# Hybrid attention and retention block with convolutional gated feed-forward, float32

A Trainium2 kernel in Tile, and a series of changes to it. Each change is traced through the code, then its result is given.

The first part forms attention and retention heads, mixes them and adds the output projection into the residual tiles `H`. The up projection then runs over 22 values of `ft`: `ft` 0 uses `plain_mm`, and each later `ft` uses seven block products (`PROD` against `TOKS`), every operand split into a high and a low part and every product given two of eight PSUM banks in turn. `up_w` and `prep` load and split weight tiles a few products ahead, DVE adds the products into `at` and `bt`, and the `conv` steps queued in `pend` filter, gate and store them to `ud`. The last part reloads `ud` with the down weights through `down_w`, accumulates in PSUM, normalises and stores the output. Inside `tc.manual_schedule(engines=ENG)` PE, DVE, ACT and Pool keep code order, while semaphores and tile slots are derived from the recorded reads and writes.

## The inputs

The reference program's inputs, by name, type and shape:

~~~text
x: float32 [1, 1024, 1024]
meta_tokens: float32 [16, 1024]
attn_norm_g: float32 [1, 1024]
w_in: float32 [1, 1024, 3080]
fox_forget_b: float32 [1, 8]
ret_norm_g: float32 [1, 512]
w_out: float32 [1, 1024, 1024]
ffn_norm_g: float32 [1, 1024]
w_up: float32 [1, 1024, 5632]
conv_w: float32 [1, 3, 2816]
conv_b: float32 [1, 2816]
w_down: float32 [1, 2816, 1024]
final_norm_g: float32 [1024]
~~~

## The kernel

This version passes the check below. Parts that the changes do not touch are left out, as marked.

~~~python
from contextlib import ExitStack, nullcontext
import numpy as np
import concourse.bass as bass
import concourse.tile as tile
from concourse import mybir
from concourse.bass import bass_isa
from concourse._compat import with_exitstack
F32 = mybir.dt.float32
F32R = mybir.dt.float32r
AF = mybir.ActivationFunctionType
ALU = mybir.AluOpType
PSUM = bass.MemoryType.PSUM
DRAM = bass.MemoryType.DRAM
P = 128
NM = 16
NF = 1024
NT = NM + NF
Q0 = 14
NQ = NT - Q0
KT = 8
NH_R = 4
NH_F = 8
NFT = 22
EPS = 1e-6
NEG = -1e30
CH_Q = [(0, 342), (342, 342), (684, 342)]
CX_T = [(0, 272), (272, 256), (528, 256), (784, 256)]
CX_Q = [(0, 258), (258, 256), (514, 256), (770, 256)]
TT = [(0, NM)] + [(NM + P * j, P) for j in range(8)]
KTILES = [(P * j, min(P, NT - P * j)) for j in range(9)]
S_AG, S_FG, S_LG, S_RG = 0, 8, 16, 24
S_CW, S_CB, S_FB, S_END = 28, 94, 116, 124
FX = {}
# ... lines 34 to 41 left out
RVW = [520, 512]
CHUNKS = [(14, 242), (256, 256), (512, 256), (768, 272)]
CW = 272
XG = [0, NM + 256, NM+512, NM+768, NT]
XT = [0, 3, 5, 7, 9]
RVE = "dve"
GL = [0, 0, 1, 1]
W1 = [1, 1, 1, 1, 1, 1, 1, 1]
XB = 4
RV = 3
LW = [[max(0, q + n - max(q, P * j)) for j in range(9) if P * j < q + n] for q, n in CHUNKS]
GRP = 2
RA, SR = 3, (6, 7, 9, 10)
NATIVE = (2, 3)
NA = 6
NB_ = 0
RB = 2
AHEAD = 1
ND = CHUNKS[3][0] - Q0
GP = 3
WARM = 9
WAB = 2
W0P = 3
NM_ = 2
SCALE = [[], [], [0, 1], [4, 5]]
SC6 = 1
SCP = 0
FIN = 1
FCH = [(0, 512), (512, 256), (768, 256)]
SU, SPR = 3, 6
NW = 514
AHEAD_W = 5
HALF = (258, 256)
PROD = ("A11", "S1", "S2", "S3", "S4", "A12", "A22")
TOKS = ("B11", "T1", "T2", "T3", "B22", "B21", "T4")
@with_exitstack
def tile_hymba_block(ctx, tc, xt, xn, wrv0, wrv1, wft, wout, wup, wdn, small, cst, rope, dtab, out):
    nc = tc.nc
    act, dve, pool, pe, sp = nc.scalar, nc.vector, nc.gpsimd, nc.tensor, nc.sync
    def f(t):
        return t.bitcast(F32)
    def mk(es, name, bufs=1, **kw):
        return es.enter_context(tc.tile_pool(name=name, bufs=bufs, reuse_waits="tile", **kw))
    cp = mk(ctx, "const")
    dr = ctx.enter_context(tc.tile_pool(name="dram", bufs=1, space=DRAM))
# ... lines 87 to 91 left out
    mix_d = [dr.tile([P, NQ], F32, name=f"mix{k}") for k in range(KT)]
    def bank(pl):
        n = names[id(pl)]
        return pl.tile([P, 512], F32, tag=n, name=n)
    sm = cp.tile([P, S_END], F32, name="sm")
    idf = cp.tile([P, P], F32, name="idf")
    idr = cp.tile([P, P], F32R, name="idr")
    ones = cp.tile([P, 1], F32, name="ones")
    epsc = cp.tile([P, 1], F32, name="epsc")
    msk = cp.tile([P, P], F32R, name="msk")
    c_d = dr.tile([3, 9 * NH_F * P], F32, name="c_d")
    rts = [cp.tile([P, 9], F32, name=f"rts{i}") for i in range(len(XG) - 1)]
    r9 = cp.tile([P, 9], F32, name="r9")
    rT = cp.tile([9, P], F32, name="rT")
    def split(hi, lo, src, eng_lo):
        act.copy(hi, src)
        eng_lo.tensor_tensor(lo, src, f(hi), op=ALU.subtract)
# ... lines 109 to 111 left out
    def xbuf(ci, name):
        return xp.tile([P, KT * 272 if ci == 0 else 2 * NQ], F32R, tag="x0" if ci == 0 else "xc", name=name,
                       bufs=2 if ci == 0 else 6)
    xc = [[xbuf(ci, f"x{e}{ci}")[:, :KT * (b - a)].rearrange("p (k n) -> p k n", k=KT) for e in "hl"]
          for ci, (a, b) in enumerate(zip(XG, XG[1:]))]
    def X(e, k, a, n):
        ci = max(i for i in range(4) if XG[i] <= a)
        return xc[ci][e][:, k, a - XG[ci]:a - XG[ci] + n]
    wb = ExitStack()
    wf = mk(wb, "wf", 2)
    rb = wf.tile([P, NT], F32, name="rb", bufs=1)
    wge = ExitStack()
    wg = mk(wge, "wg", 2)
    def stage(nm, dt=F32):
        return sp_.tile([P, NT], dt, tag="st", name=nm)
    def load_ft(name, eng_lo, after=None):
        off = FX[name]
        hs, ls = [], []
        for half in range(2):
            raw = wf.tile([P, 512], F32, tag="raw", name="f_raw", bufs=RB)
            with tc.issue_after(after.ins) if after is not None else nullcontext():
                sp.dma_start(raw, wft[:, off + half * 512:off + (half + 1) * 512])
            h = wg.tile([P, 4, P], F32R, tag="fh", name="f_hi")
            l = wg.tile([P, 4, P], F32R, tag="fl", name="f_lo")
# ... lines 136 to 139 left out
    def proj_t(unit, chunks, t0):
        hs, ls = unit
        pss = []
        for a, n in chunks:
# ... lines 144 to 149 left out
            yield pss[-1], (a, n)
    def proj_n(wt, k, ps, t0, c0, w):
        w_h, w_l = wt[k]
        x_h, x_l = X(0, k, t0, P), X(1, k, t0, P)
        pe.matmul(ps[:, :w], lhsT=x_h, rhs=w_h[:, c0:c0 + w], start=(k == 0), stop=False)
        pe.matmul(ps[:, :w], lhsT=x_h, rhs=w_l[:, c0:c0 + w], start=False, stop=False)
        pe.matmul(ps[:, :w], lhsT=x_l, rhs=w_h[:, c0:c0 + w], start=False, stop=(k == KT - 1))
    def load_rv(p, wr, pool_, k):
        w = RVW[p]
        raw = pool_.tile([P, 520], F32, tag="raw", name="rv_raw", bufs=RV)
        sp.dma_start(raw[:, :w], (wrv0, wrv1)[p][:, k * w:(k + 1) * w])
        h = wr.tile([P, 520], F32R, tag="rh", name="rv_hi", bufs=8)
        l = wr.tile([P, 520], F32R, tag="rl", name="rv_lo", bufs=8)
        split(h[:, :w], l[:, :w], raw[:, :w], (dve if RVE == "dve" or (RVE == "mix" and k % 2) else pool) if p == 0 else (dve, pool)[W1[k]])
        return h, l
    def forget_gates(bb, z):
        n = 9 * NH_F
        zf = z.rearrange("p a b -> p (a b)")
        t1, t2, t3, t4 = [bb.tile([P, n], F32, tag=f"fg{i}", name=f"fg{i}") for i in range(4)]
# ... lines 169 to 181 left out
        tri = bb.tile([P, 2 * P], F32, tag="tri", name="tri")
# ... lines 183 to 186 left out
        cs = bb.tile([P, n], F32, tag="fg3", name="cs")
        cp_ = bb.tile([P, n], F32, tag="fg1", name="cp")
# ... lines 189 to 195 left out
        ct = bb.tile([P, 2 * P], F32, tag="tri", name="ct")
        for i in range(3):
            c_ = bb.tile([P, n], F32R, tag="fg0", name="cpc")
# ... lines 199 to 205 left out
    sq_d = [dr.tile([P, NQ], F32, name=f"sq{s}") for s in range(2)]
    def head_sum(h, rs_, sq, c_):
        pool.partition_all_reduce(rs_, sq, P, bass_isa.ReduceOp.add)
        sp.dma_start(ro_d[h][:, c_], rs_[0:1, :])
    def retention(p, wt, ps_first):
        rw = RVW[p] - 256
        ots = [gp.tile([P, NQ], F32, tag="g", name="ot") for _ in range(2)]
        dts = []
        for s in range(2):
            dt = bk.tile([P, 514], F32, tag="dt", name="dt", bufs=2)
            sp.dma_start(dt, dtab[2 * p + s])
            dts.append(dt)
        rss = [bb.tile([P, P], F32, tag="rs", name="rs", bufs=2) for _ in range(2)]
        r2s = [None, None]
        if p == 0:
            z = bk.tile([P, 9, NH_F], F32, tag="z", name="z")
            pool.memset(z, 200.0)
        ev = [0]
        for b in range(4):
# ... lines 225 to 231 left out
            for j in js:
                t0, r = TT[j]
                tb = bk.tile([P, 384], F32, tag="ropet", name="ropet", bufs=3)
# ... lines 235 to 241 left out
                y = bk.tile([P, 4, 2, 32], F32, tag="ry", name="ry", bufs=2)
# ... lines 243 to 248 left out
                t1 = bk.tile([P, 4, 2, 32], F32, tag="rt1", name="rt1", bufs=2)
                t2 = bk.tile([P, 4, 2, 32], F32, tag="rt2", name="rt2", bufs=2)
# ... lines 251 to 255 left out
                nq = bk.tile([P, 384], F32R, tag="nq", name="nq", bufs=4)
                nk = bk.tile([P, 4, 64], F32R, tag="nk", name="nk", bufs=5)
# ... lines 258 to 265 left out
            for nm in ("ka", "qa", "ql", "kb", "qb"):
                if nm != "ql":
                    ops[nm] = bk.tile([P, CW], F32R, tag=nm, name=nm, bufs=2)
                def src(j, r):
                    nkf = nks[j].rearrange("p a b -> p (a b)")
                    return {"ka": nkf[:r, 0:P], "kb": nkf[:r, P:256], "qa": nqs[j][:r, 0:P],
                            "qb": nqs[j][:r, P:256], "ql": nqs[j][:r, 256:384]}[nm]
# ... lines 273 to 284 left out
            for j in js:
# ... lines 286 to 292 left out
                vn = bk.tile([P, 2, 2, P], F32R, tag="vn", name="vn", bufs=5)
# ... lines 294 to 299 left out
            for s in range(2):
# ... lines 301 to 305 left out
                for (j, q_) in keys:
# ... lines 307 to 312 left out
                    sf = bb.tile([P, 258], F32, tag="sf", name="sf", bufs=2)
                    sh = bb.tile([P, 258], F32R, tag="sh", name="sh", bufs=3)
                    sl = bb.tile([P, 258], F32R, tag="sl", name="sl", bufs=3)
# ... lines 316 to 336 left out
                if b < 3:
# ... lines 338 to 343 left out
                    R = rss[s]
                    tmp = bb.tile([P, P], F32, tag="rtmp", name="rtmp", bufs=1)
# ... lines 346 to 353 left out
                    r2 = bb.tile([P, P], F32R, tag=f"r2{s}", name="r2", bufs=2)
# ... lines 355 to 359 left out
        def fin():
            for s in range(2):
                h = 2 * p + s
                sq = bb.tile([P, NQ], F32, tag="rsq", name="rsq") if p == 0 else stage("rsq")[:, :NQ]
# ... lines 364 to 377 left out
    qz = [[bk.tile([P, CW], F32R, name=f"qz{i}{s}") for s in range(2)] for i in range(2)]
# ... lines 379 to 381 left out
    warm = cp.tile([P, 1], F32, name="warm")
# ... lines 383 to 385 left out
    XW = max(b - a for a, b in zip(XG, XG[1:]))
    lx = []
    wt0 = []
    zt = xsp.tile([P, 640], F32R, name="zt")
# ... lines 390 to 399 left out
    def load_x(k, gi):
        c0, c1 = XG[gi], XG[gi + 1]
        n = c1 - c0
        xs = xsp.tile([P, XW], F32, tag="xs", name="xs", bufs=XB)[:, :n]
        lx.append(sp.dma_start(xs, xt[:, k * NT + c0:k * NT + c1]))
        if gi == 0:
            wt0.append(load_rv(0, wr, xsp, k))
        g = sm[:, S_AG + k:S_AG + k + 1]
        act.activation(xc[gi][0][:, k, :], xs, AF.Copy, scale=g)
        dve.scalar_tensor_tensor(xc[gi][1][:, k, :], xs, g, f(xc[gi][0])[:, k, :], op0=ALU.mult, op1=ALU.subtract)
    def rt_cols(gi):
        tiles = TT[XT[gi]:XT[gi + 1]]
        n = len(tiles)
        r_ = rts[gi][:, XT[gi]:XT[gi] + n]
        for i, (t0, r) in enumerate(tiles):
            xr = xsp.tile([P, 1024], F32, tag="xr", name="xr", bufs=2)
            lx.append(sp.dma_start(xr[:r], xn[t0:t0 + r, :]))
            act.activation(xr[:r], xr[:r], AF.Square, accum_out=r_[:r, i:i + 1])
        act.activation(r_, r_, AF.Sqrt, bias=epsc, scale=1.0 / 1024)
        dve.reciprocal(r_, r_)
# ... lines 420 to 438 left out
    ro_d = [dr.tile([1, NQ], F32, name=f"ro{h}") for h in range(4)]
    def norms():
        for i, r in enumerate(rts):
            dve.tensor_copy(r9[:, XT[i]:XT[i + 1]], r[:, XT[i]:XT[i + 1]])
        rb_d = dr.tile([1, NT], F32, name="rb_d")
        ps = bank(pv)
        pe.transpose(ps[:9, :P], r9, idf)
        act.copy(rT, ps[:9, :P])
        sp.dma_start(rb_d[:, 0:NM], rT[0:1, 0:NM])
        sp.dma_start(rb_d[:, NM:].rearrange("o (j p) -> (o j) p", p=P), rT[1:9, :])
        sp.dma_start(rb, rb_d.to_broadcast([P, NT]))
# ... lines 450 to 452 left out
    mixg_d = [dr.tile([P, NQ], F32, name=f"mixg{h}") for h in range(7)]
    def gate(h, gt, o, late=False):
        for ps, (a, n) in proj_t(load_ft(f"rg{h}", (dve, pool)[GL[h]], lx[-1] if h == 0 else None), CX_Q, Q0):
            dve.tensor_tensor(gt[:, a:a + n], ps, rb[:, Q0 + a:Q0 + a + n], op=ALU.mult)
        act.activation(gt, gt, AF.Silu)
        if late:
            sp.dma_start(o, ro_d[h].to_broadcast([P, NQ]))
            dve.tensor_tensor(gt, gt, o, op=ALU.mult)
            sp.dma_start(o, mix_d[h])
        dve.scalar_tensor_tensor(gt, gt, sm[:, S_RG + h:S_RG + h + 1], o, op0=ALU.mult, op1=ALU.mult)
        sp.dma_start(mixg_d[h] if late else mix_d[h], gt)
    EARLY = 6
    units_w = ["fq0", "fk0", "fv0", "fq1", "fk1", "fv1", "rg2", "fq2", "fk2", "fv2", "rg3", "fq3", "fk3", "fv3"] + [f"wo{d}" for d in range(KT)]
    raws, wts, qst, kst = {}, {}, {}, {}
    def w_dma(u):
        if u < len(units_w):
            nm = units_w[u]
            src = wout[int(nm[2])] if nm[:2] == "wo" else wft[:, FX[nm]:FX[nm] + KT * P]
            raws[u] = []
            for hf in range(2):
                n = (NA - 4) * P if nm[:2] == "wo" and int(nm[2]) < EARLY and hf else 512
                raw = wf.tile([P, 512], F32, tag="raw", name="f_raw", bufs=RB)
                sp.dma_start(raw[:, :n], src[:, hf * 512:hf * 512 + n])
                raws[u].append((raw, n // P))
# ... lines 477 to 496 left out
    HS = (slice(0, 64), slice(64, P))
    m7 = []
    k1, kB, q1, qB, qm = [[fp.tile([P, NT], F32R, name=f"{n}{s}") for s in range(2)]
# ... lines 500 to 507 left out
    vaH = [(fq, fp)[i].tile([P, 9, 3, 64], F32R, name=f"vaH{i}") for i in range(2)]
    vaL = [(fq, fp)[i].tile([P, 9, 3, 64], F32R, name=f"vaL{i}") for i in range(2)]
# ... lines 510 to 512 left out
    mxs = [fp.tile([P, 9, 3], F32, name=f"mx{i}") for i in range(2)]
    for t in mxs:
        pool.memset(t, NEG)
    rs_d = [dr.tile([1, NQ], F32, name=f"rs{i}") for i in range(2)]
    md = [dr.tile([2, 9 * P], F32, name=f"md{i}") for i in range(2)]
    def w_split(u):
        if u < len(units_w):
            wts[u] = []
            for raw, n in raws.pop(u):
                h = wg.tile([P, 4, P], F32R, tag="fh", name="f_hi")
                l = wg.tile([P, 4, P], F32R, tag="fl", name="f_lo")
                split(h[:, :n], l[:, :n], raw.rearrange("p (a b) -> p a b", b=P)[:, :n], dve)
                wts[u].append((h, l))
    def v_tiles(vst, p, g0, g1):
        T = bank(pT)
# ... lines 528 to 540 left out
        def step1():
            dve.tensor_tensor(gt, gt, o, op=ALU.mult)
            sp.dma_start(o, mix_d[h])
        def step2():
            dve.scalar_tensor_tensor(gt, gt, sm[:, S_RG + h:S_RG + h + 1], o, op0=ALU.mult, op1=ALU.mult)
            sp.dma_start(mixg_d[h], gt)
        return [lambda: None, step1, lambda: None, step2]
    VT = ((0, 2), (2, 4), (4, 6), (6, 9))
    mt = {}
    def dense():
        late, c = [], 0
        def add(*x):
            nonlocal c
            if not late:
                c = 0
            late.extend(x)
        def tick():
            nonlocal c
            c += 1
            if late and c >= late[0][0]:
                late.pop(0)[1]()
                c = 0
        for u, nm in enumerate(units_w):
# ... lines 564 to 569 left out
            if kind in ("fq", "fk"):
                st = fq.tile([P, NT], F32, tag=kind, name=kind)
# ... lines 572 to 608 left out
    def prep_k(h):
        p, s = divmod(h, 2)
        h_, o_ = HS[s], HS[1 - s]
        prep_c(h)
        act.copy(kB[s][h_], kst[p][h_])
        dve.tensor_tensor(k1[s][o_], kst[p][h_], f(kB[s])[h_], op=ALU.subtract)
        dup[0] = sp.dma_start(f(k1[s])[h_], f(kB[s])[h_])
    def prep_c(h):
        s = h % 2
        o = 64 - 64 * s
        cd = c_d.rearrange("i (j h p) -> i j h p", h=NH_F, p=P)
        sp.dma_start(f(kB[s])[o:o + 3, 0:NM], cd[:, 0, h, 0:NM])
        sp.dma_start(f(kB[s])[o:o + 3, NM:].rearrange("i (j p) -> i j p", p=P), cd[:, 1:9, h, :])
    def prep_q(h):
        p, s = divmod(h, 2)
        h_, o_ = HS[s], HS[1 - s]
        c = slice(Q0, NT)
        act.copy(q1[s][h_, c], qst[p][h_, c])
        sp.dma_start(f(qm[s])[h_, c], f(q1[s])[h_, c])
        dve.tensor_tensor(qB[s][h_, c], qst[p][h_, c], f(q1[s])[h_, c], op=ALU.subtract)
        dup[0] = sp.dma_start(f(q1[s])[o_, c], f(q1[s])[h_, c])
# ... lines 630 to 642 left out
    def max_end(h):
        s = h % 2
        mf = fp.tile([P, 9], F32, tag="mf", name="mf", bufs=2)
        dve.tensor_reduce(mf, mxs[s], axis=mybir.AxisListType.X, op=ALU.max)
        m2 = fp.tile([P, 2, 9], F32R, tag="m2", name="m2", bufs=2)
        dve.tensor_scalar(m2[:, 0, :], mf, -1.0, None, op0=ALU.mult)
        dve.scalar_tensor_tensor(m2[:, 1, :], mf, -1.0, f(m2)[:, 0, :], op0=ALU.mult, op1=ALU.subtract)
        return m2
    def max_rows(h, m2):
        s = h % 2
        T = bank(pT)
        pe.transpose(T[:18, :P], f(m2).rearrange("p a b -> p (a b)"), idf)
        mr = fp.tile([18, P], F32, tag="mr", name="mr", bufs=1)
        act.copy(mr, T[:18, :P])
        sp.dma_start(md[s].rearrange("i (j p) -> (i j) p", p=P), mr)
        o = 64 - 64 * s + 3
        sp.dma_start(f(qB[s])[o:o + 2, Q0:P], md[s][:, 0:P - Q0])
        dup[0] = sp.dma_start(f(qB[s])[o:o + 2, P:NT], md[s][:, P:NT])
# ... lines 661 to 677 left out
    NU = len(units) // NH_F
    pt, po_ = {}, {}
    def part_s(t):
# ... lines 681 to 683 left out
        pf = fp.tile([P, 512], F32, tag="pf", name="pf", bufs=3)
        P2 = fp.tile([P, 2, 512], F32R, tag="P2", name="P2", bufs=4)
# ... lines 686 to 704 left out
    def part_d(t):
        P2, pf, spans = pt[t]
        for r, a, b in spans:
            dve.tensor_tensor(P2[:r, 1, a:b], pf[:r, a:b], f(P2)[:r, 0, a:b], op=ALU.subtract)
    o_t = {}
    def part_v(t):
# ... lines 711 to 729 left out
        if h not in o_t:
            o_t[h] = fp.tile([P, NQ], F32, tag="o", name="o", bufs=2)
# ... lines 732 to 740 left out
        if ci == 3:
            row = 64 - 64 * s
            sp.dma_start(rs_d[s], o[row:row + 1, :])
            sr = fp.tile([P, 9], F32, tag="sr", name="sr", bufs=2)
            sp.dma_start(sr[:114], rs_d[s].rearrange("o (p c) -> (o p) c", c=9))
            o_t[h] = (o, sr)
    def norm1(h):
        s = h % 2
        o, sr = o_t[h]
        dve.reciprocal(sr[:114], sr[:114])
        sp.dma_start(rs_d[s].rearrange("o (p c) -> (o p) c", c=9), sr[:114])
        rc = stage("rc")[:, :NQ] if wA[0] is None else wA[0].tile([P, NQ], F32, tag="rc", name="rc", bufs=1)
        sp.dma_start(rc[HS[s]], rs_d[s].to_broadcast([64, NQ]))
        o_t[h] = (o, rc)
# ... lines 755 to 765 left out
    def head_rstds():
        t = fp.tile([P, NQ], F32, tag="o", name="rst", bufs=2)[:114, :36]
        for h in range(4):
            sp.dma_start(t[:, 9 * h:9 * h + 9], ro_d[h].rearrange("o (p c) -> (o p) c", c=9))
        act.activation(t, t, AF.Sqrt, bias=epsc[:114], scale=1.0 / P)
        dve.reciprocal(t, t)
        for h in range(4):
            sp.dma_start(ro_d[h].rearrange("o (p c) -> (o p) c", c=9), t[:, 9 * h:9 * h + 9])
# ... lines 774 to 783 left out
    def load_m(k, m):
        raw = f(m)[:, 1, :]
        with tc.issue_after(dup[0].ins):
            sp.dma_start(raw, mixg_d[k])
    def split_m(k):
        m = mt[k]
        split(m[:, 0, :], m[:, 1, :], f(m)[:, 1, :], pool if k < NA else dve)
    hres = [dr.tile([P, NQ], F32, name=f"hres{d}") for d in range(EARLY)]
    hst = {}
    def h_load(d):
        if d < EARLY:
            hst[d] = stage("hst")[:, :NQ] if wA[0] is None else wA[0].tile([P, NQ], F32, tag="hst", name="hst", bufs=3)
            sp.dma_start(hst[d], xt[:, d * NT + Q0:(d + 1) * NT])
    def fill(u0):
# ... lines 798 to 831 left out
        w_split(u0 + EARLY + 1)
    wA, wb_done = [None], [False]
    ENG = {mybir.EngineType.PE, mybir.EngineType.DVE, mybir.EngineType.Activation, mybir.EngineType.Pool}
    LAG = 3
    so = ExitStack()
    dn = dense()
    done = [0]
    def run(upto):
        while done[0] < upto:
            c = next(dn, 0)
            if c == 0:
                done[0] = 1 << 60
            done[0] += c
    U = KT * 9 * 160
    V = U
    F = EARLY * 9 * NA * 160
    END = 11 * U + 3 * U + F + 2400
    g0 = 3 * U + U // 2
    GOAL = [g0 + (END - g0) * h // 8 for h in range(8)] + [1 << 50]
# ... lines 851 to 854 left out
    SPLIT = (4, 4, 5, 5, 6, 7, 8, 8, 9)
    with tc.manual_schedule(engines=ENG):
        for s_ in range(2):
            rs_ = fp.tile([P, NQ], F32, tag="o", name="rss", bufs=2)
            head_sum(2 + s_, rs_, sqs[s_], slice(0, NQ))
        for x in range(6):
            t = f(fp.tile([P, 2, 512], F32R, tag="P2", name="sqp", bufs=4))
# ... lines 862 to 878 left out
        run(GOAL[0])
        for t in range(len(units) + LAG):
            h, at = divmod(t, NU)
            if h < 7:
# ... lines 883 to 888 left out
            if h == 0 and at - 2 in SR:
                srow.pop(0)()
            if h == 0 and at in SR:
                srow.append(scale_rows(*divmod(SR.index(at), 2)))
            if h == 6 and at == 4:
                fqs.close()
                wA[0] = mk(fqs, "wA", side="right")
            if h == 6 and at == 4:
                m7 += [mt[7][:, 0, :], mt[7][:, 1, :]]
            if h == 6 and at == 12:
                load_m(6, mt[6])
            if h == 7 and at == 4:
                split_m(6)
            if t < len(units):
                part_s(t)
            if 0 <= t - 1 < len(units):
                part_d(t - 1)
            if 0 < h and at == 6:
                norm1(h - 1)
            if 0 < h and at == 10:
                norm2(h - 1)
            if t < len(units):
                if h < 7:
                    if at == 0 and h > 0:
# ... lines 913 to 925 left out
        run(1 << 50)
    fqs.close()
    fa.close()
    ef.close()
    pj = mk(ctx, "psj", 3, space=PSUM)
    pq = mk(ctx, "psq", 3, space=PSUM)
    pv = mk(ctx, "psv", 2, space=PSUM)
    names.update({id(pj): "psj", id(pq): "psq", id(pv): "psv"})
    ring8 = [0]
    def nbank():
        ring8[0] += 1
        return bank((pj, pj, pj, pq, pq, pq, pv, pv)[(ring8[0] - 1) % 8])
    hr_ = mk(ctx, "hr", 4, side="right")
    def big(g, name, dt=F32):
        return hr_.tile([P, 2 * NW], dt, tag="H" + g, name=name)
    H = [big("ab"[d // 4], f"H{d}") for d in range(KT)]
    fh = ExitStack()
    hp = mk(fh, "hp", 16, side="right")
    wo = mk(fh, "wo", side="right")
    def quad(pool_, name):
        return pool_.tile([P, 2, NW], F32R, tag="c", name=name)
    acc2 = stage("acc2")[:, :NQ]
    ORD = (6, 0, 1, 7, 2, 3, 4, 5)
    EB = [d for d in ORD if d < EARLY]
    CK = (KT - NA) * P
# ... lines 951 to 953 left out
    hd = [dr.tile([P, NQ], F32, name=f"hd{d}") for d in range(KT)]
    ud = [dr.tile([P, NF], F32, name=f"ud{i}") for i in range(NFT)]
    def load_w(d):
        raw = wo.tile([P, CK], F32, tag="eraw", name="wo_raw", bufs=2)
        sp.dma_start(raw, wout[d][:, NA * P:])
        wh = wo.tile([P, HALF[0]], F32R, tag="eh", name="wo_h", bufs=4)[:, :CK]
        wl = wo.tile([P, HALF[0]], F32R, tag="el", name="wo_l", bufs=4)[:, :CK]
        split(wh, wl, raw, pool)
        return wh, wl
    def rest_mm(di, d, w):
        pss = [bank(pj if di % 2 == 0 else pq) for _ in CH_Q]
# ... lines 965 to 975 left out
    def rest_h(d, pss):
        for ps, (a, n) in zip(pss, CH_Q):
            dve.tensor_tensor(H[d][:, a:a + n], ps[:, :n], H[d][:, a:a + n], op=ALU.add)
        for n in range(2):
            act.activation(hss[d][n][:, 0, :], H[d][:, n * NW:(n + 1) * NW], AF.Copy, scale=sm[:, S_FG + d:S_FG + d + 1])
        sp.dma_start(hd[d], H[d][:, :NQ])
    def rest_l(d):
        for n in range(2):
            dve.scalar_tensor_tensor(hss[d][n][:, 1, :], H[d][:, n * NW:(n + 1) * NW], sm[:, S_FG + d:S_FG + d + 1],
                                     f(hss[d][n])[:, 0, :], op0=ALU.mult, op1=ALU.subtract)
    def rest_s(d, di):
        if d == ORD[0]:
            act.activation(acc2, H[d][:, :NQ], AF.Square)
        else:
            sq = (stage("sq3") if di < 3 else fw.tile([P, 2 * NW], F32, tag="fa", name="sq3", bufs=3))[:, :NQ]
            act.activation(sq, H[d][:, :NQ], AF.Square)
            dve.tensor_tensor(acc2, acc2, sq, op=ALU.add)
    ws, tags, occ = {}, {"b": [], "w": []}, []
    def w_tile(ft, name):
        n = len(occ) - 4
        tg = "b" if ft > 2 and n % 2 else "w"
        occ.append(tags[tg][-4] if len(tags[tg]) >= 4 else -9)
        tags[tg].append(n)
        ws[ft, name] = (big("b", name, F32R)[:, :1024].rearrange("p (e n) -> p e n", e=2) if tg == "b"
                        else wu.tile([P, 2, 512], F32R, tag="wp", name=name, bufs=4))
        return ws[ft, name]
    def w_slot(n):
        tg = "b" if n >= 14 and n % 2 else "w"
        return tags[tg][-4] if len(tags[tg]) >= 4 else -9
    def up_w():
        for ft in range(NFT):
            raws_ = []
            for kh in range(2):
                raw = big("a", "u_raw")[:, :1024] if ft > 2 else wu.tile([P, 1024], F32, tag="raw", name="u_raw", bufs=2)
                sp.dma_start(raw, wup[ft, :, kh * 1024:(kh + 1) * 1024])
                raws_.append(raw)
            A11, A21, A12, A22 = (raws_[kh][:, ab * 512:(ab + 1) * 512] for kh, ab in ((0, 0), (0, 1), (1, 0), (1, 1)))
            def put(name, src_):
                t = w_tile(ft, name)
                split(t[:, 0, :], t[:, 1, :], src_, pool)
            if ft == 0:
                for n_, s_ in (("A11", A11), ("A12", A12), ("A21", A21), ("A22", A22)):
                    put(n_, s_)
                    yield
                continue
            put("A11", A11)
            yield
            s3 = fw.tile([P, 512], F32, tag="s3", name="s3", bufs=1)
            pool.tensor_tensor(s3, A11, A21, op=ALU.subtract)
            pool.tensor_tensor(A21, A21, A22, op=ALU.add)
            put("S1", A21)
            yield
            pool.tensor_tensor(A21, A21, A11, op=ALU.subtract)
            put("S2", A21)
            yield
            put("S3", s3)
            yield
            pool.tensor_tensor(A21, A12, A21, op=ALU.subtract)
            put("S4", A21)
            yield
            put("A12", A12)
            yield
            put("A22", A22)
            yield
    wgen = up_w()
    def prep(g):
        while len(occ) - 4 < 7 * (NFT - 1) and len(occ) - 4 - g <= AHEAD_W and w_slot(len(occ) - 4) < g:
            next(wgen)
    def wk(w, k):
        return (w[:, e, (k % 4) * P:(k % 4 + 1) * P] for e in range(2))
    def plain_mm(ab, k, ki, pss, chunks):
        w_h, w_l = wk(ws[0, f"A{ab + 1}{k // 4 + 1}"], k)
        for i, (w_, hl) in enumerate(((w_h, 0), (w_h, 1), (w_l, 0))):
            for ps, (n, a, b) in zip(pss, chunks):
                pe.matmul(ps[:, :b - a], lhsT=w_, rhs=hss[k][n][:, hl, a:b],
                          start=(ki == 0 and i == 0), stop=(ki == KT - 1 and i == 2))
    def prod(w, toks, pss):
        for k in range(4):
            w_h, w_l = wk(w, k)
            for i, (w_, hl) in enumerate(((w_h, 0), (w_h, 1), (w_l, 0))):
                for j, ps in enumerate(pss):
                    a = j * HALF[0]
                    pe.matmul(ps[:, :HALF[j]], lhsT=w_, rhs=toks[k][:, hl, a:a + HALF[j]],
                              start=(k == 0 and i == 0), stop=(k == 3 and i == 2))
    def conv(ft, at, bt):
        cw = [sm[:, S_CW + 22 * i + ft:S_CW + 22 * i + ft + 1] for i in range(3)]
        ca = fw.tile([P, 2 * NW], F32, tag="fa", name="ca", bufs=3)[:, :NF]
        def c0():
            act.activation(ca, at[:, 0:NF], AF.Copy, scale=cw[0])
        def c1():
            dve.scalar_tensor_tensor(ca, at[:, 1:1 + NF], cw[1], ca, op0=ALU.mult, op1=ALU.add)
            dve.scalar_tensor_tensor(ca, at[:, 2:2 + NF], cw[2], ca, op0=ALU.mult, op1=ALU.add)
        def c2():
            act.activation(ca, ca, AF.Silu, bias=sm[:, S_CB + ft:S_CB + ft + 1])
        def c3():
            dve.tensor_tensor(bt, bt, ca, op=ALU.mult)
            sp.dma_start(ud[ft], bt)
        return [c0, c1, c2, lambda: None, c3]
    def down_w(ft, hf, i):
        if i == 0:
            wr_, ur = (wu.tile([P, 1024], F32, tag="raw", name=n, bufs=2) for n in ("d_raw", "u_raw2"))
        elif i == 1:
            wr_, ur = (big("a", n)[:, :1024] for n in ("d_raw", "u_raw2"))
        else:
            wr_ = eq.tile([P, 1024], F32, tag="draw", name="d_raw")
            ur = eq.tile([P, 512], F32, tag="uraw", name="u_raw2")
        ur = ur[:, :512]
        sp.dma_start(wr_, wdn[ft])
        sp.dma_start(ur, ud[ft][:, hf * 512:hf * 512 + 512])
        if i > 1:
            wh, wl, u = (eq.tile([P, 1024], F32R, tag=n, name=n, bufs=3) for n in ("d_hi", "d_lo", "u"))
        else:
            wh, wl, u = (big(g, n, F32R)[:, :1024] for g, n in zip(("bbb", "baa")[i], ("d_hi", "d_lo", "u")))
        u = u.rearrange("p (e n) -> p e n", e=2)
        split(wh, wl, wr_, dve)
        split(u[:, 0, :], u[:, 1, :], ur, dve)
        return u, wh, wl
    toks = {}
    ew = {}
    with tc.manual_schedule(engines=ENG):
# ... lines 1096 to 1101 left out
        for di, d in enumerate(ORD):
            pss = rest_mm(di, d, ew.pop(d) if d < EARLY else wts[units_w.index(f"wo{d}")])
            rest_h(d, pss)
            if di:
# ... lines 1106 to 1110 left out
            if d == 7:
                wb.close()
                wu = mk(fh, "wu", side="right")
            if di in (4, 5):
                next(wgen)
                next(wgen)
        rest_l(ORD[-1])
        wa.close()
        fw = mk(fh, "fw", side="right")
        hqs = ExitStack()
        hq = mk(hqs, "hq", 12)
        on = fw.tile([P, P], F32, name="on")
        pool.memset(on, 1.0)
        for di, d in enumerate(ORD):
# ... lines 1125 to 1130 left out
        at0 = fw.tile([P, 2 * NW], F32, tag="fa", name="at", bufs=3)
# ... lines 1132 to 1136 left out
        fr2 = fw.tile([P, 9], F32, name="fr2")
# ... lines 1138 to 1143 left out
        for j, (t0, r) in enumerate(tts):
            dgs2.append(fw.tile([P, P], F32, tag="dg2", name="dg2", bufs=3))
            if j % 2:
                act.activation(dgs2[j][:r, :r], idf[:r, :r], AF.Copy, scale=fr2[:r, j:j + 1])
            else:
                dve.tensor_scalar(dgs2[j][:r, :r], idf[:r, :r], fr2[:r, j:j + 1], None, op0=ALU.mult)
        for ki, k in enumerate(ORD):
            if ki == 4:
# ... lines 1152 to 1161 left out
        def q_(n, k):
            r, c = divmod(n, 2)
            return H[k + 4 * r][:, c * NW:(c + 1) * NW]
        n_c = [0]
        def tok(name, k, src_):
            t = quad(hq if n_c[0] < 12 else hp, name)
            n_c[0] += 1
            toks.setdefault(name, []).append(t)
            split(t[:, 0, :], t[:, 1, :], src_, dve)
        def toks_of(name):
            for k in range(4):
                if name == "T1":
                    dve.tensor_tensor(q_(0, k), q_(1, k), q_(0, k), op=ALU.subtract)
                elif name == "T2":
                    dve.tensor_tensor(q_(0, k), q_(3, k), q_(0, k), op=ALU.subtract)
                elif name == "T3":
                    dve.tensor_tensor(q_(1, k), q_(3, k), q_(1, k), op=ALU.subtract)
                elif name == "T4":
                    dve.tensor_tensor(q_(0, k), q_(2, k), q_(0, k), op=ALU.subtract)
                tok(name, k, q_({"B22": 3, "B21": 2, "T3": 1}.get(name, 0), k))
        toks_of("B11")
        next(wgen)
        toks_of("T1")
        for ps, a in zip(pb, (0, 512)):
            act.copy(bt0[:, a:a + 512], ps)
# ... lines 1187 to 1190 left out
        next(wgen)
        toks_of("T2")
        next(wgen)
        pend = conv(0, at0, bt0)
        pend.pop(0)()
        st = {}
        for ft in range(1, NFT):
            e_ = {n: [f(wo.tile([P, HALF[0]], F32R, tag=tg, name=n, bufs=4)) for _ in range(2)]
                  for n, tg in (("p1", "eh"), ("u2", "eh"), ("v", "el"), ("u3", "el"))}
            at = fw.tile([P, 2 * NW], F32, tag="fa", name="at", bufs=3)
            bt = stage("bt")[:, :NF]
            for s_, (wn, tn) in enumerate(zip(PROD, TOKS)):
                ps = [nbank() for _ in range(2)]
                if s_ < 2:
                    p5 = ps
                prod(ws.pop((ft, wn)), toks[tn], ps)
                if ft > 1:
                    prep(7 * (ft - 1) + s_)
                if ft == NFT - 1 and s_ in (4, 5):
                    st[s_ - 4] = down_w(s_ - 4, 0, s_ - 4)
                if s_ == 0:
                    for j in range(2):
                        act.copy(e_["p1"][j][:, :HALF[j]], ps[j][:, :HALF[j]])
                if ft == 1 and s_ < 2:
                    toks_of(TOKS[s_ + 3])
                    prep(s_)
                for j in range(2):
                    n = HALF[j]
                    m = n - 2 * j
                    for o, x, y in (
# ... lines 1221 to 1225 left out
                            ((at[:, j * 258:j * 258 + n], ps[j][:, :n], e_["p1"][j][:, :n]),),
                            ((bt[:, j * 256:j * 256 + 256], ps[j][:, 2 - 2 * j:258 - 2 * j], e_["u3"][j][:, 2 - 2 * j:258 - 2 * j]),))[s_]:
                        dve.tensor_tensor(o, x, y, op=ALU.add)
                if ft == 1 and s_ > 1:
                    if s_ + 3 < 7:
                        toks_of(TOKS[s_ + 3])
                    prep(s_)
                if pend and (ft > 1 or s_ > 3):
                    pend.pop(0)()
                if ft == NFT - 1 and s_ == 2:
                    hqs.close()
                    eq = mk(ctx, "eq", 2)
            pend = pend + conv(ft, at, bt)
            pend.pop(0)()
        for g in pend:
            g()
    fh.close()
    es = mk(ctx, "es", 2, side="right")
    acs, prs, prb, fos, fr, left, late = {}, {}, {}, {}, {}, {}, {}
    def down_mm(ps, st, n, c0, d, first, stop):
        u, wh, wl = st
        w_h, w_l = wh[:, d * P:(d + 1) * P], wl[:, d * P:(d + 1) * P]
        pe.matmul(ps, lhsT=w_h, rhs=u[:, 0, c0:c0 + n], start=first, stop=False)
        pe.matmul(ps, lhsT=w_h, rhs=u[:, 1, c0:c0 + n], start=False, stop=False)
        pe.matmul(ps, lhsT=w_l, rhs=u[:, 0, c0:c0 + n], start=False, stop=stop)
    def down_h(ps, c0, n, d):
        hsl = H[d][:, 2 + c0:2 + c0 + n]
        dve.tensor_tensor(hsl, hsl, ps, op=ALU.add)
    def square(ci, d):
        c0, n = FCH[ci]
        hsl = H[d][:, 2 + c0:2 + c0 + n]
        x = ci, d // 4
        if d % 4 == 0:
            acs[x] = es.tile([P, 512], F32, tag="ac", name="ac3", bufs=4)[:, :n]
            act.activation(acs[x], hsl, AF.Square)
        else:
            sq = es.tile([P, 512], F32, tag="sq4", name="sq4", bufs=4)[:, :n]
# ... lines 1263 to 1269 left out
    def late_add(t):
        if divmod(t, 8) in late:
            x = acs[t // 8, 1]
            dve.tensor_tensor(x, x, late.pop(divmod(t, 8)), op=ALU.add)
    def sums(ci):
        m = FCH[ci][1] // P
        parts = [acs[ci, 0], acs[ci, 1]] + [late[x] for x in sorted(late) if x[0] == ci]
        fr[ci] = es.tile([P, 4], F32, tag="fr", name="fr", bufs=3)[:, :m]
        pss = [bank(pj) for _ in range(m if ci == 2 else 1)]
        if ci == 2:
            cols = [ps[:, :1] for ps in pss]
            todo = [(e, j) for e in range(len(parts)) for j in range(m)]
        else:
            cols = [pss[0][:, j:j + 1] for j in range(m)]
            todo = [(e, j) for j in range(m) for e in range(len(parts))]
        for e, j in todo:
            pe.matmul(cols[j], lhsT=parts[e][:, j * P:(j + 1) * P], rhs=ones, start=(e == 0), stop=(e == len(parts) - 1))
        for i, ps in enumerate(pss):
            w_ = m // len(pss)
            act.activation(fr[ci][:, i * w_:(i + 1) * w_], ps[:, :w_], AF.Sqrt, bias=epsc, scale=1.0 / 1024)
    def spread(ci):
        dve.reciprocal(fr[ci], fr[ci])
        n = FCH[ci][1]
        prs[ci] = bank(pv)[:, :n]
        dgs = []
        for j in range(n // P):
            dgs.append(es.tile([P, P], F32, tag="dg", name="dg", bufs=4))
            if ci == 2 and j == 0:
                dve.tensor_scalar(dgs[-1], idf, fr[ci][:, j:j + 1], None, op0=ALU.mult)
            else:
                act.activation(dgs[-1], idf, AF.Copy, scale=fr[ci][:, j:j + 1])
        return dgs
    def spread_mm(ci, dgs):
        for j, dg in enumerate(dgs):
            pe.matmul(prs[ci][:, j * P:(j + 1) * P], lhsT=on2, rhs=dg, start=True, stop=True)
    def fo_tile(ci, d):
        n = FCH[ci][1]
        m = 512 // n
        if (ci, d // m) not in fos:
            fos[ci, d // m] = es.tile([P, m, n], F32, tag=f"fo{n}", name="fo", bufs=8)
        return fos[ci, d // m][:, d % m, :]
    def fo_store(ci, d):
        c0, n = FCH[ci]
        m = 512 // n
        b = d // m
        left[ci, b] = left.get((ci, b), m) - 1
        if not left[ci, b]:
            sp.dma_start(out[b * m * P:(b + 1) * m * P, c0:c0 + n].rearrange("(a p) n -> p a n", p=P), fos[ci, b])
    def fo_dve(ci, d):
        c0, n = FCH[ci]
        dve.scalar_tensor_tensor(fo_tile(ci, d), H[d][:, 2 + c0:2 + c0 + n], sm[:, S_LG + d:S_LG + d + 1], prs[ci],
                                 op0=ALU.mult, op1=ALU.mult)
        fo_store(ci, d)
    def fo_act(ci, d):
        c0, n = FCH[ci]
        if ci not in prb:
            prb[ci] = es.tile([P, 512], F32, tag="prs", name="prs")[:, :n]
            act.copy(prb[ci], prs[ci])
        act.activation(fo_tile(ci, d), H[d][:, 2 + c0:2 + c0 + n], AF.Copy, scale=sm[:, S_LG + d:S_LG + d + 1])
    def fo_pool(ci, d):
        ot = fo_tile(ci, d)
        pool.tensor_tensor(ot, ot, prb[ci], op=ALU.mult)
        fo_store(ci, d)
    with tc.manual_schedule(engines=ENG):
        on2 = es.tile([P, P], F32, name="on2", bufs=1)
        pool.memset(on2, 1.0)
        seq = [(hf, ft) for hf in range(2) for ft in range(NFT)]
        H = [None] * KT
        ac0 = None
        P0 = [nbank() for _ in range(KT)]
        for i, (hf, ft) in enumerate(seq):
            if i + 2 < len(seq):
                st[i + 2] = down_w(seq[i + 2][1], seq[i + 2][0], i + 2)
            if i == 3:
                H = [big("ab"[d // 4], f"H{d}") for d in range(KT)]
                for d in range(KT):
                    sp.dma_start(H[d][:, :NQ], hd[d])
            if hf == 0:
                for d in range(KT):
                    down_mm(P0[d], st[i], 512, 0, d, ft == 0, ft == NFT - 1)
                    if ft == NFT - 1:
                        down_h(P0[d], 0, 512, d)
            elif ft < NFT - 2:
                if ft == 0:
                    P1 = [nbank() for _ in range(KT)]
                for d in range(KT):
                    down_mm(P1[d], st[i], 512, 0, d, ft == 0, ft == NFT - 3)
                    if ft == NFT - 3:
                        down_h(P1[d], 512, 512, d)
                if 1 <= ft <= 8:
                    square(0, ft - 1)
                elif ft == 9:
                    dve.tensor_tensor(acs[0, 0], acs[0, 0], acs[0, 1], op=ALU.add)
                    prs[0] = es.tile([P, 512], F32, tag="rb0", name="rb0", bufs=1)
# ... lines 1364 to 1369 left out
        dgs = {}
        fin_ = (st[len(seq) - 2], st[len(seq) - 1])
        for t in range(KT, 3 * KT):
            ci, d = divmod(t, KT)
            c0, n = FCH[ci]
            ps = bank(pq)[:, :n]
            for e in range(2):
                down_mm(ps, fin_[e], n, c0 - 512, d, e == 0, e == 1)
            if ci == 2 and d == SU:
                sums(ci - 1)
            if ci == 2 and d == SPR:
                spread_mm(ci - 1, dgs[ci - 1])
            down_h(ps, c0, n, d)
            square(ci, d)
            if t < 23:
# ... lines 1385 to 1406 left out
def _tables():
    f64 = np.float64
    inv = (np.float32(1.0) / (np.float32(10000.0) ** (np.arange(32, dtype=np.float32) / np.float32(32)))).astype(np.float32)
    t = np.arange(NT)
    ang = ((t + 112).astype(np.float32)[:, None] * inv[None, :]).astype(np.float32).astype(f64)
    cos, sin = np.cos(ang), np.sin(ang)
    blk0 = np.where(t < NM, NM, NM + 256 * ((t - NM) // 256))
    gam = 1.0 - 2.0 ** (-5.0 - np.arange(NH_R))
    rope = np.zeros((2, P, 9, 384), np.float32)
    for p in range(2):
        ws = [gam[2 * p + s] ** (t - blk0) for s in range(2)]
        ws += [gam[2 * p + s] ** (blk0 + 256 - t) * 0.125 for s in range(2)]
        cw = np.stack([w[:, None] * cos for w in ws], 1)
        sw = np.stack([np.stack([-w[:, None] * sin, w[:, None] * sin], 1) for w in ws], 1)
        row = np.concatenate([cw.reshape(NT, 128), sw.reshape(NT, 256)], 1)
        for j, (t0, r) in enumerate(TT):
# ... lines 1423 to 1425 left out
    for h in range(NH_R):
        g = gam[h]
        gi = g ** -256.0
        k, q = n[:, None], n[None, :]
        same = (k // 64) == (q // 64)
        dtab[h, :, 0:128] = gi * np.where(q >= k, 1.0, np.where(same, g ** (2.0 * np.maximum(k - q, 0)), 0.0))
        dtab[h, :, 128:256] = gi
        k, q = np.arange(NM)[:, None], np.arange(Q0, Q0 + 258)[None, :]
        dtab[h, :NM, 256:514] = gi * np.where(q >= k, 1.0, g ** (2.0 * np.maximum(k - q, 0)))
    cst = np.zeros((P, 3 * P), np.float32)
    cst[:, 0:P] = np.eye(P)
    cst[:, P:2 * P] = n[:, None] <= n[None, :]
    cst[:, 2 * P:] = 1.0
    return cst, rope.reshape(2, P, 9 * 384), dtab
def _pack(inputs):
    a = {k: np.asarray(v) for k, v in inputs.items()}
    tr = lambda w: w.reshape(-1, P, w.shape[1]).transpose(1, 0, 2)
    xt = tr(np.concatenate([a["meta_tokens"], a["x"][0]], 0).T)
    W = a["w_in"][0]
# ... lines 1445 to 1461 left out
def kernel(**inputs):
# ... lines 1463 to 1466 left out
    args = [nc.dram_tensor(n, v.shape, mybir.dt.from_np(v.dtype), kind="ExternalInput").ap() for n, v in arrays.items()]
    o = nc.dram_tensor("out_0_dram", (NF, NF), F32, kind="ExternalOutput").ap()
# ... lines 1469 to 1474 left out
~~~

## The check

Each version is built for the chip and then run in the instruction-level simulator with its race detector on. The run must end, and the outputs must be finite and agree with the reference within bounds. A version can fail by a data race (a PSUM bank conflict among them), a semaphore race, a deadlock, NaN or inf, wrong values, a read of memory that it has not written, or a refusal by the build. The simulator fills memory that was never written with NaN and refuses most reads of bytes that still belong to an earlier tile. Tile gives a tile its slot at its first write; tiles of one tag take their slots in the order in which the code first writes them, while other ready work may be reordered; a deadlock over slots is found when the kernel is built.

## Change 1, to the kernel above

~~~diff
--- before.py
+++ after.py
@@ -1025,10 +1025,10 @@
             pool.tensor_tensor(A21, A21, A22, op=ALU.add)
             put("S1", A21)
             yield
-            pool.tensor_tensor(A21, A21, A11, op=ALU.subtract)
+            pool.tensor_tensor(A21, A22, A11, op=ALU.subtract)
             put("S2", A21)
             yield
-            put("S3", s3)
+            put("S3", A11)
             yield
             pool.tensor_tensor(A21, A12, A21, op=ALU.subtract)
             put("S4", A21)
~~~

The change computes S2 as A22 minus A11 instead of S1 minus A11, and fills S3 from A11 instead of from s3. Two things are to be checked: whether A11 and A22 still hold their loaded blocks when the new operations read them, and whether the products of S1 to S4 with TOKS still sum to the four output quadrants.

`A11`, `A21`, `A12` and `A22` are 512-column views of two raw tiles, each written by one `sp.dma_start`. Apart from the low parts that `split` writes, the Pool operations write only `s3` and, three times, `A21`; `A11` and `A22` are only read. The slot of the first raw tile stays held until `put("S4", A21)`, that of the second until `put("A22", A22)`. Both blocks still hold their loaded values at the new reads.

`toks_of` makes T1 = B12 - B11, T2 = B22 - B12 + B11, T3 = B22 - B12 and T4 = B21 - T2. The weights are now S1 = A21 + A22, S2 = A22 - A11, S3 = A11 and S4 = A12 - A22 + A11. `A21` is a term of S1 alone, and S1 meets only T1, so `A21` enters the seven products solely as A21·B12 - A21·B11.

The second output row needs A21·B11 + A22·B21 for one token half and A21·B12 + A22·B22 for the other. No sum of the products contains one `A21` term without the other. A11·B11 + S2·T2 + S3·T3 + A22·T4, which should give the first of them, comes to A22·B21. Every `ft` from 1 to 21 therefore feeds wrong values to `ud` and the output.

Verdict: it gives wrong values.

Result: the version gave wrong values.

~~~text
output 0 (1, 1024, 1024): relative error 7.144e-01 (under 2e-2 is asked for); farthest at (0, 858, 407): -6.290121078491211 for 5.959824085235596
~~~

## Change 2, to the kernel above

~~~diff
--- before.py
+++ after.py
@@ -1211,8 +1211,9 @@
                 if s_ == 0:
                     for j in range(2):
                         act.copy(e_["p1"][j][:, :HALF[j]], ps[j][:, :HALF[j]])
-                if ft == 1 and s_ < 2:
-                    toks_of(TOKS[s_ + 3])
+                if ft == 1:
+                    if s_ + 3 < 7:
+                        toks_of(TOKS[s_ + 3])
                     prep(s_)
                 for j in range(2):
                     n = HALF[j]
~~~

The change makes the block before the additions call prep for every s_ of ft 1 and toks_of for every s_ with `s_ + 3 < 7`, and leaves the block after the additions as it was. Two things are to be checked: whether prep keeps its order of weight tiles over all its calls, and whether all quad tiles that toks_of writes find hp slots freed by reads issued earlier.

For `ft` 1 and `s_` 2 to 6, `prep(s_)` now runs twice. Its loop tests only `occ`, `tags` and g, which nothing but `next(wgen)` changes, so the second call finds its loop already ended. The generator fixes the sequence of tiles; their order stands.

`toks_of` also runs twice, for B21 at `s_` 2 and for T4 at `s_` 3. The first 12 quads (B11, T1, T2) went to `hq`; the rest go to `hp`, which has 16 slots. T3, B22 and B21 take 12. The second B21 set takes the last four, but `prod` reads entries 0 to 3 only, so these are released after their own splits and T4 takes them. Now T3, B22, B21 and T4 hold all 16, and `prod` reads each of them in every `ft` up to 21.

The first write to a tile of the second T4 set is `act.copy(hi, src)`, which waits for a slot that only products of `ft` 21 can free. Those products need weights whose `act.copy` in `split` stands behind it on ACT, which keeps code order. ACT waits for PE and PE for ACT: a deadlock.

Verdict: it deadlocks.

Result: the version deadlocked.

~~~text
DeadlockException: Deadlock detected!
Tile u_raw_8847 (needed by I-8848, InstDMACopy from kernel.py::1010) is waiting for a slot of tag 'Ha' of pool 'hr' (bufs=4); all of that tag's slots are held by H0_7574, H1_7575, H2_7576, H3_7577.
Tile d_raw_13508 (needed by I-13510, InstDMACopy from kernel.py::1083) is waiting for a slot of tag 'raw' of pool 'wu' (bufs=2); all of that tag's slots are held by u_raw_8599, u_raw_8601.
Tile T4_8558 (needed by I-8559, InstTensorCopy from kernel.py::107) is waiting for a slot of tag 'c' of pool 'hp' (bufs=16); all of that tag's slots are held by B21_8477, B21_8480, B21_8483, B21_8486, B22_8435, B22_8438, B22_8441, B22_8444, T3_8394, T3_8398, T3_8402, T3_8406, T4_8535, T4_8539, T4_8543, T4_8547.
[cut]
~~~

## Change 3, to the kernel above

~~~diff
--- before.py
+++ after.py
@@ -992,8 +992,8 @@
             dve.tensor_tensor(acc2, acc2, sq, op=ALU.add)
     ws, tags, occ = {}, {"b": [], "w": []}, []
     def w_tile(ft, name):
-        n = len(occ) - 4
-        tg = "b" if ft > 2 and n % 2 else "w"
+        n = len(occ) - 8
+        tg = "b" if ft > 3 and n % 2 else "w"
         occ.append(tags[tg][-4] if len(tags[tg]) >= 4 else -9)
         tags[tg].append(n)
         ws[ft, name] = (big("b", name, F32R)[:, :1024].rearrange("p (e n) -> p e n", e=2) if tg == "b"
@@ -1006,7 +1006,7 @@
         for ft in range(NFT):
             raws_ = []
             for kh in range(2):
-                raw = big("a", "u_raw")[:, :1024] if ft > 2 else wu.tile([P, 1024], F32, tag="raw", name="u_raw", bufs=2)
+                raw = big("a", "u_raw")[:, :1024] if ft > 3 else wu.tile([P, 1024], F32, tag="raw", name="u_raw", bufs=2)
                 sp.dma_start(raw, wup[ft, :, kh * 1024:(kh + 1) * 1024])
                 raws_.append(raw)
             A11, A21, A12, A22 = (raws_[kh][:, ab * 512:(ab + 1) * 512] for kh, ab in ((0, 0), (0, 1), (1, 0), (1, 1)))
~~~

The change makes w_tile count from len(occ) - 8 and moves the switch to the big tiles from ft 3 to ft 4, leaving prep and w_slot unchanged. Two things are to be checked: whether each split that prep issues waits only on a prod that can finish without it, and whether the raw tiles of ft 3 get wu slots freed by earlier splits.

Weight tile m = `len(occ) - 4` is read by product m, and `prep(g)` is issued after product g. The numbers in `tags` are now m - 4, and "b" is still empty for odd m from 15 to 19, so `w_slot(m) < g` never stops the loop; `AHEAD_W` does, at m ≤ g + 5. Up to m = 20 every tile is in `wp` with four slots, so tile m replaces m - 4 ≤ g + 1. From 21 on, odd tiles go to `Hb`, and a replaced tile is at most g.

The worst split thus waits on product g + 1. That product needs weight g + 1, split earlier; its tokens, made up to g + 3 before `prep(g)` in `ft` 1; and two banks of the ring of eight, those of product g - 3, drained by copies or additions issued before `prep(g)`. All of these are issued before the waiting copy, so it finishes.

Tag `raw` of `wu` has two slots, and `ft` 3 replaces the two raw tiles of `ft` 2. Their last reader is the split of `A22`, m = 13, issued before the generator reaches the new loads. It waits on product 9 at most, which finishes as shown.

Verdict: it passes the check.

Result: the version passed the check.
